# A change to a kernel

A Trainium2 kernel in raw Bass. Each change is traced through the code before it is run; then its result is given, and at the end why.

## The inputs

From the reference program:

~~~python
D_MODEL = 1024
BATCH = 1
SEQ = 256
DEPTH = 1
RET_HEADS = 8
RET_DK = 64
RET_DV = 128
DN_HEADS = 8
DN_DK = 128
DN_DV = 128
CHUNK = 128
SHORT_CONV = 4
FFN_CONV = 3
D_FF = 2816
ROPE_BASE = 10000.0
EPS = 1e-6
GN_EPS = 1e-5
RET_QK = RET_HEADS * RET_DK
RET_V = RET_HEADS * RET_DV
DN_QK = DN_HEADS * DN_DK
DN_V = DN_HEADS * DN_DV
SPLITS = (RET_QK, RET_QK, RET_V, RET_V, DN_QK, DN_QK, DN_V, DN_V, DN_HEADS, DN_HEADS, D_MODEL, D_MODEL)
D_IN = sum(SPLITS)
DN_CONV_CH = 2 * DN_QK + DN_V
DEPTH_2 = 2
N_META = 16
N_MIXERS = 2
EXPAND = 2
D_INNER = EXPAND * D_MODEL
RMS_EPS = 1e-6
N_RWKV_LAYERS = (DEPTH_2 + 1) // 2
N_MLA_LAYERS = DEPTH_2 // 2
RWKV_HEAD = 64
RWKV_HEADS = D_INNER // RWKV_HEAD
DECAY_LORA = 64
AAA_LORA = 64
RWKV_WIDTHS = (D_INNER, D_INNER, D_INNER, D_INNER, DECAY_LORA, AAA_LORA)
N_LERP = len(RWKV_WIDTHS)
RWKV_IN = sum(RWKV_WIDTHS)
GN_EPS_2 = 64e-5
MLA_HEADS = 16
QK_NOPE = 128
QK_ROPE = 64
V_HEAD = 128
Q_LORA = 512
KV_LORA = 256
Q_BLOCK = 128
def setup_inputs(seed=0):
    out = dict(first_inputs(seed))
    for name, value in second_inputs(seed + 1).items():
        if name != "x":
            out[name + "_2"] = value
    return out
def setup_inputs(seed=0):
    import zlib
    import numpy as np
    out = dict(_drawn_inputs(seed))
    spreads = {}
    factors = {'ffn_conv_b': 3.617,
     'rwkv_k_k_2': 3.21,
     'rwkv_ln_w_2': 2.977,
     'mla_q_norm_2': 5.043,
     'mla_kv_norm_2': 3.786,
     'rwkv_ln_b_2': 3.705}
    for name, (base, spread) in spreads.items():
        noise = np.random.default_rng([zlib.crc32(name.encode()), seed]).standard_normal(out[name].shape)
        drawn = base * np.exp(spread * noise) if base else spread * noise
        out[name] = __import__('jax').numpy.asarray(drawn.astype(out[name].dtype))
    for name, factor in factors.items():
        out[name] = (out[name] * factor).astype(out[name].dtype)
    return out
~~~

## The kernel

This version passes the check below. Parts that the changes do not touch are left out, as marked.

~~~python
from contextlib import ExitStack
import numpy as np
import concourse.bass as bass
from concourse import mybir
F32 = mybir.dt.float32
ALU = mybir.AluOpType
ACT = mybir.ActivationFunctionType
AX_X = mybir.AxisListType.X
P = 128
D = 1024
DT = D // P
T1 = 256
META = 16
T2 = T1 + META
H1 = 8
CH = 128
DFF = 2816
FT = DFF // P
# ... lines 19 to 26 stand in the diff
LEVELS = 7
EPS = 1e-6
GN_EPS = 1e-5
# ... lines 30 to 37 stand in the diff
RW_G, RW_WLO = 3 * INNER, 4 * INNER
MLA_CKV, MLA_ROPE, MLA_G = 512, 768, 832
# ... lines 40 to 90 left out
def constants():
# ... lines 92 to 103 left out
    for l in range(LEVELS):
        s = 1 << l
        lv[l] = ((i // s) % 2 == 1) & ((j // s) == (i // s) - 1)
    out["levels"] = lv.transpose(1, 0, 2).reshape(P, -1)
    sel = np.zeros((P, H1, P))
# ... lines 109 to 119 stand in the diff
    ang = (np.arange(T2, dtype=f)[None, :] * inv[lane % 32][:, None]).astype(f).astype(np.float64)
    sign = np.where(lane < 32, -1.0, 1.0)[:, None]
    out["cos"], out["sin"] = np.cos(ang), np.sin(ang) * sign
    neg = -3.0e38
    m = np.zeros((P, 384))
# ... lines 125 to 143 left out
def build(nc, xT, metaT, wstream, vecs, consts, decays, wdbda, wlora, outT):
    ctx = ExitStack()
    with ctx:
        def sb(name, shape):
            return ctx.enter_context(nc.sbuf_tensor(name, shape, F32))
        sems = {}
        def S(name):
            if name not in sems:
                sems[name] = ctx.enter_context(nc.semaphore(name))
            return sems[name]
        loaded = [S(f"weights_loaded{i}") for i in range(SLOTS)]
        ring = sb("ring", [P, SLOTS * CB * P])
        h = sb("h", [P, DT, T2])
        u = sb("u", [P, DT, T2])
        vec = sb("vec", [P, NVEC])
        con = sb("con", [P, NCONST])
# ... lines 160 to 170 stand in the diff
            elif len(dims) == 3:
                v = v.rearrange("p (a b c) -> p a b c", a=dims[0], b=dims[1])
            elif len(dims) == 4:
                v = v.rearrange("p (a b c d) -> p a b c d", a=dims[0], b=dims[1], c=dims[2])
            taken[0] = at + n
            return v
# ... lines 177 to 213 left out
        down = area(taken[0], 8, T1)
        xs = area(0, 4, DT, T2)
# ... lines 216 to 237 stand in the diff
        ckvn = area(taken[0], 2, T2)
        kr = area(taken[0], 2, T2)
# ... lines 240 to 248 left out
        bank = [ctx.enter_context(nc.psum_tensor(f"bank{i}", [P, 512], F32)) for i in range(8)]
        def C(name, n=P, rows_=P):
            return con[0:rows_, COFF[name]:COFF[name] + n]
        def V(name, t, rows_=P):
            return vec[0:rows_, VOFF[name] + t:VOFF[name] + t + 1]
        def eps_col(i):
# ... lines 255 to 260 stand in the diff
        block = ctx.enter_context(nc.Block())
        outputs = gemm_sizes()
        starts = np.cumsum([0] + outputs)
        assert starts[-1] == NBLOCKS, (starts[-1], NBLOCKS)
        last_reader = [int(np.searchsorted(starts, min((c + 1) * CB, NBLOCKS), side="left")) for c in range(NCHUNKS)]
# ... lines 266 to 268 left out
        def _(sp):
            sp.dma_start(h[:, :, META:], xT).then_inc(S("x_loaded"), 16)
            sp.dma_start(vec[:, :], vecs).then_inc(S("vec_loaded"), 16)
            sp.dma_start(con[:, :], consts).then_inc(S("con_loaded"), 16)
            for c in range(NCHUNKS):
                if c >= SLOTS:
                    sp.wait_ge(S("proj_done"), order_ids[last_reader[c - SLOTS] - 1])
                sp.dma_start(ring[:, (c % SLOTS) * CB * P:(c % SLOTS + 1) * CB * P], wstream[c])\
                  .then_inc(loaded[c % SLOTS], 16)
# ... lines 278 to 281 left out
            sp.dma_start(outT, h[:, :, META:]).then_inc(S("out_stored"), 16)
            sp.wait_ge(S("out_stored"), 16)
        @block.tensor
        def _(pe):
# ... lines 286 to 288 left out
            def weights(width=1):
                b = blk[0]
                c = b // CB
                if c > seen[0]:
                    seen[0] = c
                    pe.wait_ge(loaded[c % SLOTS], 16 * (c // SLOTS + 1))
                at = (b % (CB * SLOTS)) * P
                blk[0] += width
                return ring[:, at:at + width * P]
            def free_bank():
                if pn[0] >= 2:
                    pe.wait_ge(S("proj_taken"), pn[0] - 1)
# ... lines 301 to 381 left out
                ins = nc.tensor.matmul(bank[3][:, 8 * j:8 * j + 8], rows[0:8, r, c * CH:(c + 1) * CH], C("ident", 8, 8),
                                       start=True, stop=True)
            ins.then_inc(S("cols_done"), 1)
            pe.wait_ge(S("l2_done"), 8)
            for g in range(4):
# ... lines 387 to 401 left out
                        nc.tensor.matmul(bank[6][:, m * P:(m + 1) * P], conv[:, 16 + hd, t], C("ident"), start=True, stop=True)
                        ins = nc.tensor.matmul(bank[7][:, m * P:(m + 1) * P], conv[:, hd, t], C("ident"), start=True, stop=True)
# ... lines 404 to 407 left out
                    ins = nc.tensor.matmul(bank[3][:, m * P:(m + 1) * P], AMd[:, 0, m, :], C("ident"), start=True, stop=True)
# ... lines 409 to 446 left out
                nc.tensor.matmul(bank[6][:, :], C("mean128"), sq2, start=True, stop=True).then_inc(S("dn_var"), 1)
# ... lines 448 to 465 left out
            pe.wait_ge(S("lerped"), 1)
# ... lines 467 to 474 left out
            def lora(j, p):
                b = free_bank()
                r = slice(64 * j, 64 * j + 64)
# ... lines 478 to 573 stand in the diff
            norm(DT, T2)
            pe.wait_ge(S("u_ready"), 3)
# ... lines 576 to 580 left out
            pe.wait_ge(S("proj_taken"), pn[0])
            nc.tensor.matmul(bank[3][:, 0:T2], C("perm"), kr[:, 0, :], start=True, stop=True).then_inc(S("kr_swapped"), 1)
# ... lines 583 to 594 left out
            def swap_q(hd):
                pe.wait_ge(S("proj_taken"), raw_ready[hd])
# ... lines 597 to 601 left out
            for hd in range(AH):
# ... lines 603 to 605 left out
                pe.wait_ge(S("proj_taken"), in_ready[hd])
# ... lines 607 to 623 left out
                    ins = nc.tensor.matmul(o, src, C("ident", n, n), start=True, stop=True)
# ... lines 625 to 639 left out
        def _(act):
            taken_n = [0]
            chain = [0]
            def link(ins):
                chain[0] += 1
                ins.then_inc(S("act_chain"), 1)
                act.wait_ge(S("act_chain"), chain[0])
# ... lines 647 to 716 left out
            for g in range(4):
# ... lines 718 to 726 left out
                for i in range(2):
# ... lines 728 to 732 left out
                    ins = nc.scalar.activation(kbg[:, i, :], bank[7][:, (2 * i + 1) * P:(2 * i + 2) * P], ACT.Copy,
                                               scale=cols[:, 40 + hd:41 + hd])
# ... lines 735 to 740 left out
                nc.scalar.activation(vn0, bank[2][:, 256:512], ACT.Copy).then_inc(S("dn_wv_taken"), 1)
                act.wait_ge(S("dn_s"), g + 1)
                nc.scalar.activation(S1, bank[3][:, 0:256], ACT.Copy).then_inc(S("dn_s_taken"), 1)
                act.wait_ge(S("dn_v1"), g + 1)
                nc.scalar.activation(vn1, bank[4][:, 0:256], ACT.Copy).then_inc(S("dn_v1_taken"), 1)
                act.wait_ge(S("dn_o"), g + 1)
                nc.scalar.activation(sq2, bank[5][:, :], ACT.Square).then_inc(S("dn_o_sq"), 1)
                act.wait_ge(S("dn_var"), g + 1)
                nc.scalar.activation(rn2, bank[6][:, :], ACT.Sqrt, bias=eps_col(0)).then_inc(S("dn_sd"), 1)
# ... lines 750 to 777 left out
            act.wait_ge(S("proj_done"), order_ids[taken_n[0]])
            i = taken_n[0]
            taken_n[0] += 1
# ... lines 781 to 789 stand in the diff
                    take(g, ACT.Sigmoid, n=T2, bias=V("rwkv_a0_2", p))
                elif j == 5:
# ... lines 792 to 837 stand in the diff
            act.wait_ge(S("proj_taken"), taken_n[0])
# ... lines 839 to 846 left out
            act.wait_ge(S("proj_taken"), taken_n[0])
# ... lines 848 to 863 left out
            for hd in range(AH):
# ... lines 865 to 870 left out
                nc.scalar.activation(pr2[0:META, pb, :], pr2[0:META, pb, :], ACT.Exp, scale=SCALE_A, bias=nm[0:META, pb, 5:6],
                                     accum_out=nm[0:META, pb, 8:9]).then_inc(S("at_exp"), 1)
                act.wait_ge(S("at_pT"), hd + 1)
                nc.scalar.activation(pT[:, pb, 0:416], bank[6][:, 0:416], ACT.Copy)
                nc.scalar.activation(pT[0:META, pb, 416:432], bank[6][0:META, 416:432], ACT.Copy).then_inc(S("at_pT_taken"), 1)
# ... lines 876 to 880 left out
        def _(dve):
            chain = [0]
            V_ = nc.vector
            def link(ins):
                chain[0] += 1
                ins.then_inc(S("dve_chain"), 1)
                dve.wait_ge(S("dve_chain"), chain[0])
# ... lines 888 to 903 left out
            for s, first in enumerate((8, 0, 16)):
                dve.wait_ge(S("proj_taken"), 12 + 8 * (s + 1))
                for tap in (3, 0, 1, 2):
                    for b in range(8):
                        w = V("dn_conv_w", tap * 24 + first + b)
                        src, dst = raw[:, 8 * s + b, tap:tap + T1], conv[:, 8 * s + b, :]
# ... lines 910 to 1014 left out
            V_.tensor_tensor(h[:, :, META:], h[:, :, META:], conv[:, 0:8, :], ALU.add).then_inc(S("h_ready"), 1)
# ... lines 1016 to 1019 left out
            for m in range(FT + 1):
                if m < FT:
                    s = 2 * (m % 2)
                    dve.wait_ge(S("proj_taken"), 92 + 2 * m + 2)
# ... lines 1024 to 1026 left out
                    for tap in (2, 0, 1):
                        for j in range(2):
                            w = V("ffn_conv_w", tap * 44 + j * FT + m)
                            src, dst = up[:, s + j, tap:tap + T1], upc[:, s + j, :]
# ... lines 1031 to 1043 left out
            dve.wait_ge(S("proj_taken"), n0 + 8)
            V_.tensor_tensor(h[:, :, META:], h[:, :, META:], down, ALU.add).then_inc(S("h_ready"), 1)
# ... lines 1046 to 1048 left out
            norm([u[:, t, :] for t in range(DT)], [h[:, t, :] for t in range(DT)],
                 [V("norm_pre_2", t) for t in range(DT)], T2, None)
            V_.tensor_scalar(dx[:, :, 0:1], u[:, :, 0:1], -1.0, None, ALU.mult)
            link(V_.tensor_tensor(dx[:, :, 1:], u[:, :, 0:T2 - 1], u[:, :, 1:], ALU.subtract))
            for row, dst in ((4, xs_wa[:, 0]), (5, xs_wa[:, 1]), (1, xs[:, 0]), (0, xs[:, 1]), (2, xs[:, 2]), (3, xs[:, 3])):
                for t in range(DT):
# ... lines 1055 to 1125 stand in the diff
                     [V("norm_post_2", 8 * layer + t) for t in range(DT)], T2, None)
                V_.tensor_tensor(h[:, :, :], h[:, :, :], mo, ALU.add).then_inc(S(out_signal), 1)
# ... lines 1128 to 1139 left out
            V_.tensor_tensor(kr[:, 1, :], kr[:, 1, :], kr[:, 0, :], ALU.add).then_inc(S("kr_ready"), 1)
            def rotate_q(hd):
# ... lines 1142 to 1145 left out
                V_.tensor_tensor(q[:, 2, :], q[:, 1, :], q[:, 0, :], ALU.add).then_inc(S("qr_ready"), 1)
            rotate_q(0)
            for hd in range(AH):
# ... lines 1149 to 1155 left out
                V_.tensor_tensor(pr2[0:META, pb, :], bank[4][0:META, 0:T2], C("amask2", T2, META), ALU.add).then_inc(S("at_masked"), 1)
# ... lines 1157 to 1161 left out
                V_.tensor_scalar(nm[0:META, pb, 5:6], nm[0:META, pb, 2:3], -SCALE_A, None, ALU.mult).then_inc(S("at_max"), 1)
# ... lines 1163 to 1167 left out
                V_.tensor_scalar(pr2[0:META, pb, :], pr2[0:META, pb, :], nm[0:META, pb, 11:12], None, ALU.mult).then_inc(S("at_probs"), 1)
# ... lines 1169 to 1174 left out
        def _(pool):
            for g in range(4):
                pool.wait_ge(S("dn_A"), g + 1)
                for l in range(LEVELS):
                    if l >= 2:
                        pool.wait_ge(S("dn_y"), 6 * g + l - 2) if l >= 3 else pool.wait_ge(S("dn_step"), 7 * g + 1)
                    elif g >= 1:
# ... lines 1182 to 1193 stand in the diff
    n += [DT]
    for p in range(PAIRS):
# ... lines 1196 to 1202 left out
def kernel(**inputs):
# ... lines 1204 to 1208 left out
    for b, (w, r0, pieces) in enumerate(weight_order()):
        at = 0
# ... lines 1211 to 1240 left out
~~~

## The check

Each version is built for the chip and then run in the instruction-level simulator with its race detector on. The run must end, and the outputs must be finite and agree with the reference within bounds. A version can fail by a data race, a semaphore race, a deadlock, NaN or inf, wrong values, a read of memory that it has not written, or a refusal by the build. The simulator fills memory that was never written with NaN and refuses most reads of bytes that still belong to an earlier tile.

## Change 1, to the kernel above

~~~diff
--- before.py
+++ after.py
@@ -19,8 +19,7 @@
 RH = 32
 RN = 64
 PAIRS = RH // 2
-RC = 68
-NRC = T2 // RC
+RCH = [(0, META), (META, CH), (META + CH, CH)]
 INNER = 2048
 IT = INNER // P
 AH = 16
@@ -30,8 +29,9 @@
 GN_EPS_2 = 64e-5
 DECAY_C = float(np.exp(-0.5))
 SCALE_A = float(192 ** -0.5)
+ARENA = 29870
 CB = 16
-SLOTS = 8
+SLOTS = 7
 SPLITS = (512, 512, 1024, 1024, 1024, 1024, 1024, 1024, 8, 8, 1024, 1024)
 OFF = [int(v) for v in np.cumsum((0,) + SPLITS)]
 O_RQ, O_RK, O_RV, O_RG, O_DQ, O_DK, O_DV, O_DZ, O_DB, O_DA, O_GR, O_GD = OFF[:12]
@@ -109,11 +109,14 @@
     for h in range(H1):
         sel[h, h] = 1
     out["sel"] = sel.reshape(P, -1)
-    st, ca = (i > j)[:RC, :RC], (i >= j)[:RC, :RC]
-    m1, m2 = np.zeros((P, 2, RC)), np.zeros((P, 2, RC))
-    m1[:RC, 0], m1[:RC, 1], m2[:RC, 0], m2[:RC, 1] = st, -1.0 * ca, st, ca
-    out["mask_bk"] = np.concatenate([m1.reshape(P, -1), m2.reshape(P, -1)], axis=1)
-    out["reset"] = np.broadcast_to((np.arange(T2) % RC != 0) * 1.0, (P, T2))
+    for name, n in (("mask_rw", P), ("mask_rw0", META)):
+        m = np.zeros((P, 4, n))
+        m[:n, 0] = m[:n, 2] = (i > j)[:n, :n]
+        m[:n, 3] = (i >= j)[:n, :n]
+        m[:, 1] = -m[:, 3]
+        out[name] = m.reshape(P, -1)
+    starts = [t for t, _ in RCH]
+    out["reset"] = np.broadcast_to(~np.isin(np.arange(T2), starts) * 1.0, (P, T2))
     out["eps"] = np.broadcast_to(np.array([EPS, GN_EPS, GN_EPS_2]), (P, 3))
     inv = (f(10000.0) ** (-np.arange(0, 64, 2, dtype=f) / f(64))).astype(f)
     lane = np.arange(P) % 64
@@ -160,11 +163,11 @@
         sq = sb("sq", [P, DT, T2])
         sd = sb("sd", [P, T2])
         rs = sb("rs", [P, T2])
-        arena = sb("arena", [P, 27500])
+        arena = sb("arena", [P, ARENA])
         taken = [0]
         def area(at, *dims):
             n = int(np.prod(dims))
-            assert at + n <= 27500, (at, n)
+            assert at + n <= ARENA, (at, n)
             v = arena[:, at:at + n]
             if len(dims) == 2:
                 v = v.rearrange("p (a b) -> p a b", a=dims[0])
@@ -216,22 +219,33 @@
         dx = area(8704, DT, T2)
         xs_wa = area(8704 + 2176, 2, DT, T2)
         yo = area(8704, PAIRS, T2)
-        lo = area(8704 + 6528, T2)
+        cs, dd, Wc, kk2, sdk, kp = [area(13056 + i * T2, T2) for i in range(6)]
+        Wi, Wp, tk, kkn = cs, dd, kk2, sdk
+        lo = area(15232, T2)
+        gin = area(taken[0], 2, 6, T2)
         wl = area(taken[0], INNER)
-        gin = area(taken[0], 2, 6, T2)
-        f_off = taken[0]
-        cs, dd, Wc, Wi, Wp, kk2, sdk, kkn, kp, tk = [area(f_off + i * T2, T2) for i in range(10)]
-        ar = area(taken[0], 2, T2)
+        ar = area(taken[0], 2, 2, T2)
         bk = area(taken[0], 2, T2)
-        GG = area(taken[0], NRC, 2, 4 * RC)
-        AMr = area(f_off, 8, RC)
-        AMr2 = area(f_off + 5 * T2, 8, RC)
+        GG = area(taken[0], 2, 4, 4 * P)
+        G0 = area(taken[0], 2, 2, 4 * META)
+        tok = area(taken[0], 2, 3, 3, P)
+        bonv = area(taken[0], 2, T2)
+        sqr, sdn = rs[:, :], sd[:, :]
+        mids, fcol = area(taken[0], 2), area(taken[0], 2, 2)
         sqf = sq[:, :, :].rearrange("p a b -> p (a b)")
         uf = u[:, :, :].rearrange("p a b -> p (a b)")
-        Tr, Ur, Yr = [sqf[:, i * 8 * RC:(i + 1) * 8 * RC].rearrange("p (a b) -> p a b", a=8) for i in range(3)]
-        Zs, nSA, S0 = [sqf[:, 24 * RC + i * P:24 * RC + (i + 1) * P] for i in range(3)]
-        tok = uf[:, 0:NRC * 3 * P].rearrange("p (a b c) -> p a b c", a=NRC, b=3)
-        bon, ys = [uf[:, NRC * 3 * P + i * T2:NRC * 3 * P + (i + 1) * T2] for i in range(2)]
+        def four(flat, at):
+            return flat[:, at:at + 4 * P].rearrange("p (a b) -> p a b", a=4)
+        Ur = [four(uf, 0), four(uf, 512)]
+        Tr = four(uf, 1024)
+        Yr = [four(uf, 1536), four(sqf, 0)]
+        AMr = [four(sqf, 512), four(sqf, 1024)]
+        Zs, nSA = sqf[:, 1536:1664], sqf[:, 1664:1792]
+        S0 = uf[:, 2048:2176]
+        ys = sqf[:, 1792:1792 + T2]
+        T0, Y0, = [area(taken[0], 2, META) for _ in range(2)]
+        U0 = [area(taken[0], 2, META) for _ in range(2)]
+        AM0 = [area(taken[0], 2, META) for _ in range(2)]
         cq = area(0, 4, T2)
         ckv = area(taken[0], 2, T2)
         cqn = area(taken[0], 4, T2)
@@ -255,6 +269,10 @@
             return con[:, COFF["eps"] + i:COFF["eps"] + i + 1]
         levels = con[:, COFF["levels"]:COFF["levels"] + LEVELS * P].rearrange("p (l n) -> p l n", l=LEVELS)
         sel = con[:, COFF["sel"]:COFF["sel"] + H1 * P].rearrange("p (l n) -> p l n", l=H1)
+        def parts(ap, l, odd):
+            return ap.rearrange("p m (b e s) -> p m b e s", e=2, s=1 << l)[:, :, :, odd, :]
+        def packed(ap, l):
+            return ap.rearrange("p (m b s) -> p m b s", m=4, s=1 << l)
         def over(ap, n):
             r, c = ap.shape
             return ap.unsqueeze(1).to_broadcast([r, n, c])
@@ -478,96 +496,155 @@
                 nc.tensor.matmul(b[:, 0:T2], wl[r, p * P:(p + 1) * P], lo[r, :], start=True, stop=True)\
                     .then_inc(S("proj_done"), 1)
             def rwkv_project(p, j):
-                if j == 0 and p >= 1:
-                    pass
+                if p >= PAIRS:
+                    return
                 if j < 2:
                     lora(j, p)
                 else:
                     project(lambda k: xs[:, j - 2, k, :], DT, T2)
+            def grams(p, c):
+                t0, n = RCH[c]
+                t = slice(t0, t0 + n)
+                banks = ((5, 6), (2, 3), (4, 7))[c]
+                for i in range(2):
+                    for j in range(2):
+                        r = slice(64 * j, 64 * j + 64)
+                        ins = nc.tensor.matmul(bank[banks[j]][0:n, i * 2 * n:(i + 1) * 2 * n], bk[r, i, t], ar[r, p % 2, :, t],
+                                               start=True, stop=True)
+                ins.then_inc(S("rw_grams"), 1)
+            def to_tokens(p, c, b):
+                t0, n = RCH[c]
+                for j, src in enumerate((gin[:, p % 2, 4, :], bk[:, 1, :], bk[:, 0, :])):
+                    ins = nc.tensor.transpose(bank[b][0:n, j * P:(j + 1) * P], src[:, t0:t0 + n], C("ident"))
+                ins.then_inc(S("rw_toks"), 1)
+            def gram_of(p, c, j, i):
+                n = RCH[c][1]
+                g = G0[0:n, p % 2, j, :] if c == 0 else GG[:, p % 2, 2 * (c - 1) + j, :]
+                return g[:, i * n:(i + 1) * n]
+            def chain_z(p, c):
+                t0, n = RCH[c]
+                t = slice(t0, t0 + n)
+                if c >= 1:
+                    pe.wait_ge(S("rw_state_taken"), 2 * p + c)
+                    nc.tensor.matmul(bank[5][0:n, 0:P], ar[:, p % 2, 0, t], S0, start=True, stop=False)
+                for j in range(2):
+                    f = slice(64 * j, 64 * j + 64)
+                    ins = nc.tensor.matmul(bank[5][0:n, f], gram_of(p, c, j, 2), tok[0:n, p % 2, c, 0, f],
+                                           start=c == 0, stop=c == 0 or j == 1)
+                ins.then_inc(S("rw_z"), 1)
+                if c >= 1:
+                    nc.tensor.matmul(bank[7][:, t], S0, ar[:, p % 2, 1, t], start=True, stop=False).then_inc(S("rw_s0_read"), 1)
+            def chain_sa(p, c):
+                n = RCH[c][1]
+                pe.wait_ge(S("rw_z_taken"), 3 * p + c + 1)
+                for j in range(2):
+                    f = slice(64 * j, 64 * j + 64)
+                    inv = U0[p % 2][0:n, j, :] if c == 0 else Ur[p % 2][:, 2 * (c - 1) + j, :]
+                    ins = nc.tensor.matmul(bank[6][0:n, f], inv, Zs[0:n, f], start=True, stop=True)
+                ins.then_inc(S("rw_sa"), 1)
+            def chain_y(p, c):
+                t0, n = RCH[c]
+                t = slice(t0, t0 + n)
+                pe.wait_ge(S("rw_sa_taken"), 3 * p + c + 1)
+                if c < 2:
+                    nc.tensor.matmul(bank[5][:, 0:P], tok[0:n, p % 2, c, 1, :], tok[0:n, p % 2, c, 0, :], start=True, stop=False)
+                    nc.tensor.matmul(bank[5][:, 0:P], tok[0:n, p % 2, c, 2, :], nSA[0:n, :], start=False, stop=True)\
+                        .then_inc(S("rw_state"), 1)
+                for j in range(2):
+                    f = slice(64 * j, 64 * j + 64)
+                    nc.tensor.matmul(bank[7][f, t], nSA[0:n, f], gram_of(p, c, j, 1), start=c == 0, stop=False)
+                    ins = nc.tensor.matmul(bank[7][f, t], tok[0:n, p % 2, c, 0, f], gram_of(p, c, j, 3), start=False, stop=True)
+                ins.then_inc(S("rw_yc"), 1)
+            def center(p):
+                pe.wait_ge(S("rw_ys"), p + 1)
+                nc.tensor.matmul(bank[5][:, 0:T2], C("center64"), ys, start=True, stop=True).then_inc(S("rw_centered"), 1)
+            def variance(p):
+                pe.wait_ge(S("rw_sq"), p + 1)
+                nc.tensor.matmul(bank[6][:, 0:T2], C("mean64"), sqr, start=True, stop=True).then_inc(S("rw_var"), 1)
             pe.wait_ge(S("proj_taken"), pn[0])
             pe.wait_ge(S("wl_loaded"), 16)
-            for j in range(6):
+            for j in range(5):
                 rwkv_project(0, j)
             for p in range(PAIRS):
                 pe.wait_ge(S("rw_kk2"), p + 1)
                 nc.tensor.matmul(bank[2][:, 0:T2], C("ones64"), kk2, start=True, stop=True).then_inc(S("rw_kksum"), 1)
+                if p >= 2:
+                    variance(p - 2)
+                rwkv_project(p, 5)
+                for j in range(3):
+                    rwkv_project(p + 1, j)
                 pe.wait_ge(S("rw_feats"), p + 1)
-                nc.tensor.matmul(bank[2][:, 0:T2], C("ones64"), tk, start=True, stop=True).then_inc(S("rw_bonus"), 1)
-                vcur = gin[:, p % 2, 4, :]
-                for c in range(NRC):
-                    t = slice(c * RC, (c + 1) * RC)
-                    if c >= 1:
-                        pe.wait_ge(S("rw_grams_taken"), 4 * p + c)
-                    for i in range(2):
-                        for j in range(2):
-                            r = slice(64 * j, 64 * j + 64)
-                            ins = nc.tensor.matmul(bank[3 + j][0:RC, i * 2 * RC:(i + 1) * 2 * RC], bk[r, i, t], ar[r, :, t],
-                                                   start=True, stop=True)
-                    ins.then_inc(S("rw_grams"), 1)
-                    if c >= 1:
-                        pe.wait_ge(S("rw_toks_taken"), 4 * p + c)
-                    for j, src in enumerate((vcur, bk[:, 1, :], bk[:, 0, :])):
-                        ins = nc.tensor.matmul(bank[7][0:RC, j * P:(j + 1) * P], src[:, t], C("ident"), start=True, stop=True)
-                    ins.then_inc(S("rw_toks"), 1)
+                if p >= 2:
+                    pe.wait_ge(S("rw_pair_done"), p - 1)
+                nc.tensor.matmul(bank[3][:, 0:T2], C("ones64"), tk, start=True, stop=True).then_inc(S("rw_bonus"), 1)
+                grams(p, 0)
+                pe.wait_ge(S("rw_bonus_taken"), p + 1)
+                grams(p, 1)
+                grams(p, 2)
+                pe.wait_ge(S("rw_grams_taken"), 3 * p + 1)
+                to_tokens(p, 1, 5)
+                to_tokens(p, 2, 6)
+                pe.wait_ge(S("rw_toks_taken"), 3 * p + 1)
+                to_tokens(p, 0, 5)
+                am, T, U, Y = AMr, Tr, Ur[p % 2], Yr
                 pe.wait_ge(S("rw_mask"), 7 * p + 1)
-                pe.wait_ge(S("rw_grams_taken"), 4 * p + 4)
-                for m in range(8):
-                    ins = nc.tensor.matmul(bank[5 + m // 4][0:RC, (m % 4) * RC:(m % 4 + 1) * RC], AMr[0:RC, m, :],
-                                           C("ident", RC, RC), start=True, stop=True)
+                pe.wait_ge(S("rw_grams_taken"), 3 * p + 3)
+                for m in range(4):
+                    nc.tensor.transpose(bank[2][:, m * P:(m + 1) * P], am[0][:, m, :], C("ident"))
+                for j in range(2):
+                    ins = nc.tensor.transpose(bank[3][0:META, j * META:(j + 1) * META], AM0[0][0:META, j, :], C("ident", META, META))
                 ins.then_inc(S("rw_first"), 1)
                 for l in range(1, LEVELS):
+                    short = l < 4
                     pe.wait_ge(S("rw_mask"), 7 * p + l + 1)
                     pe.wait_ge(S("rw_step"), 7 * p + l)
-                    am = (AMr, AMr2)[l % 2]
-                    for m in range(8):
-                        ins = nc.tensor.matmul(bank[3 + m // 4][0:RC, (m % 4) * RC:(m % 4 + 1) * RC], am[0:RC, m, :],
-                                               Tr[0:RC, m, :], start=True, stop=True)
+                    for m in range(4):
+                        ins = nc.tensor.matmul(bank[2][:, m * 64:(m + 1) * 64], am[l % 2][:, m, :],
+                                               parts(T[:, m:m + 1, :], l, 0)[:, 0], start=True, stop=True)
+                    if short:
+                        for j in range(2):
+                            ins = nc.tensor.matmul(bank[2][0:META, 256 + j * META:256 + (j + 1) * META], AM0[l % 2][0:META, j, :],
+                                                   T0[0:META, j, :], start=True, stop=True)
                     ins.then_inc(S("rw_y"), 1)
-                    if p + 1 < PAIRS:
-                        rwkv_project(p + 1, l - 1)
+                    if l == 1:
+                        pe.wait_ge(S("rw_toks_taken"), 3 * p + 3)
+                    if p >= 1:
+                        (chain_z, chain_y)[(l - 1) % 2](p - 1, (l - 1) // 2)
                     pe.wait_ge(S("rw_y_taken"), 6 * p + l)
                     if l < LEVELS - 1:
-                        for m in range(8):
-                            nc.tensor.matmul(bank[5 + m // 4][0:RC, (m % 4) * RC:(m % 4 + 1) * RC], Ur[0:RC, m, :],
-                                             Yr[0:RC, m, :], start=True, stop=True)
-                    for m in range(8):
-                        ins = nc.tensor.matmul(bank[3 + m // 4][0:RC, (m % 4) * RC:(m % 4 + 1) * RC], Yr[0:RC, m, :],
-                                               Ur[0:RC, m, :], start=True, stop=True)
+                        for m in range(4):
+                            nc.tensor.matmul(bank[3][:, m * 64:(m + 1) * 64], U[:, m, :],
+                                             parts(Y[l % 2][:, m:m + 1, :], l, 0)[:, 0], start=True, stop=True)
+                        if short:
+                            for j in range(2):
+                                nc.tensor.matmul(bank[3][0:META, 256 + j * META:256 + (j + 1) * META], U0[p % 2][0:META, j, :],
+                                                 Y0[0:META, j, :], start=True, stop=True)
+                    for m in range(4):
+                        ins = nc.tensor.matmul(bank[4][:, m * 64:(m + 1) * 64], Y[l % 2][:, m, :],
+                                               parts(U[:, m:m + 1, :], l, 1)[:, 0], start=True, stop=True)
+                    if short:
+                        for j in range(2):
+                            ins = nc.tensor.matmul(bank[4][0:META, 256 + j * META:256 + (j + 1) * META], Y0[0:META, j, :],
+                                                   U0[p % 2][0:META, j, :], start=True, stop=True)
                     ins.then_inc(S("rw_delta"), 1)
-                pe.wait_ge(S("rw_step"), 7 * p + 7)
-                pe.wait_ge(S("rw_toks_taken"), 4 * p + 4)
-                for c in range(NRC):
-                    t = slice(c * RC, (c + 1) * RC)
-                    if c >= 1:
-                        pe.wait_ge(S("rw_state_taken"), 3 * p + c)
-                        nc.tensor.matmul(bank[7][:, t], S0, ar[:, 1, t], start=True, stop=False)
-                        nc.tensor.matmul(bank[5][0:RC, 0:P], ar[:, 0, t], S0, start=True, stop=False)
-                    for j in range(2):
-                        f = slice(64 * j, 64 * j + 64)
-                        ins = nc.tensor.matmul(bank[5][0:RC, f], GG[0:RC, c, j, 2 * RC:3 * RC], tok[0:RC, c, 0, f],
-                                               start=c == 0, stop=c == 0 or j == 1)
-                    ins.then_inc(S("rw_z"), 1)
-                    pe.wait_ge(S("rw_z_taken"), 4 * p + c + 1)
-                    for j in range(2):
-                        f = slice(64 * j, 64 * j + 64)
-                        ins = nc.tensor.matmul(bank[6][0:RC, f], Ur[0:RC, 2 * c + j, :], Zs[0:RC, f], start=True, stop=True)
-                    ins.then_inc(S("rw_sa"), 1)
-                    pe.wait_ge(S("rw_sa_taken"), 4 * p + c + 1)
-                    if c < NRC - 1:
-                        nc.tensor.matmul(bank[3][:, 0:P], tok[0:RC, c, 1, :], tok[0:RC, c, 0, :], start=True, stop=False)
-                        nc.tensor.matmul(bank[3][:, 0:P], tok[0:RC, c, 2, :], nSA[0:RC, :], start=False, stop=True)\
-                            .then_inc(S("rw_state"), 1)
-                    for j in range(2):
-                        f = slice(64 * j, 64 * j + 64)
-                        nc.tensor.matmul(bank[7][f, t], nSA[0:RC, f], GG[0:RC, c, j, RC:2 * RC], start=c == 0, stop=False)
-                        ins = nc.tensor.matmul(bank[7][f, t], tok[0:RC, c, 0, f], GG[0:RC, c, j, 3 * RC:4 * RC], start=False,
-                                               stop=True)
-                    ins.then_inc(S("rw_yc"), 1)
-                pe.wait_ge(S("rw_ys"), p + 1)
-                nc.tensor.matmul(bank[3][:, 0:T2], C("center64"), ys, start=True, stop=True).then_inc(S("rw_centered"), 1)
-                pe.wait_ge(S("rw_sq"), p + 1)
-                nc.tensor.matmul(bank[4][:, 0:T2], C("mean64"), kk2, start=True, stop=True).then_inc(S("rw_var"), 1)
-                pe.wait_ge(S("rw_pair_done"), p + 1)
+                    if p >= 1 and l % 2 == 1:
+                        chain_sa(p - 1, (l - 1) // 2)
+                    if l == 2:
+                        rwkv_project(p + 1, 3)
+                    if l == 4:
+                        rwkv_project(p + 1, 4)
+                if p >= 1:
+                    center(p - 1)
+            pe.wait_ge(S("rw_step"), 7 * PAIRS)
+            variance(PAIRS - 2)
+            pe.wait_ge(S("rw_pair_done"), PAIRS - 1)
+            for c in range(3):
+                chain_z(PAIRS - 1, c)
+                chain_sa(PAIRS - 1, c)
+                chain_y(PAIRS - 1, c)
+            center(PAIRS - 1)
+            variance(PAIRS - 1)
+            pe.wait_ge(S("rw_pair_done"), PAIRS)
             for _m in range(8):
                 project(lambda k: yo[:, k, :], IT, T2)
             norm(DT, T2)
@@ -781,9 +858,12 @@
             nc.scalar.activation(lo[0:64, :], bank[i % 2][0:64, 0:T2], ACT.Tanh)
             nc.scalar.activation(lo[64:128, :], bank[i % 2][64:128, 0:T2], ACT.Copy).then_inc(S("proj_taken"), 1)
             def take_rwkv(p, j):
+                if p >= PAIRS:
+                    return
                 g = gin[:, p % 2, j, :]
                 if j == 0 and p >= 2:
-                    act.wait_ge(S("rw_pair_done"), p - 1)
+                    act.wait_ge(S("rw_toks_taken"), 3 * p - 3)
+                    act.wait_ge(S("rw_bonus_taken"), p - 1)
                 if j == 0:
                     take(g, ACT.Sigmoid, n=T2, bias=V("rwkv_w0_2", p))
                 elif j == 1:
@@ -792,46 +872,88 @@
                     take(g, ACT.Silu, n=T2)
                 else:
                     take(g, n=T2)
-            for j in range(6):
+            k_taken = {}
+            def chain_z(p, c):
+                n = RCH[c][1]
+                act.wait_ge(S("rw_z"), 3 * p + c + 1)
+                nc.scalar.activation(Zs[0:n, :], bank[5][0:n, 0:P], ACT.Copy).then_inc(S("rw_z_taken"), 1)
+            def chain_sa(p, c):
+                n = RCH[c][1]
+                act.wait_ge(S("rw_sa"), 3 * p + c + 1)
+                if c >= 1 or p >= 1:
+                    act.wait_ge(S("rw_yc"), 3 * p + c)
+                nc.scalar.activation(nSA[0:n, :], bank[6][0:n, 0:P], ACT.Copy).then_inc(S("rw_sa_taken"), 1)
+            def take_ys(p):
+                act.wait_ge(S("rw_yc"), 3 * p + 3)
+                if p >= 1:
+                    act.wait_ge(S("rw_centered"), p)
+                nc.scalar.activation(ys, bank[7][:, 0:T2], ACT.Copy).then_inc(S("rw_ys"), 1)
+            def square(p):
+                act.wait_ge(S("rw_centered"), p + 1)
+                if p >= 1:
+                    act.wait_ge(S("rw_var"), p)
+                nc.scalar.activation(sqr, bank[5][:, 0:T2], ACT.Square).then_inc(S("rw_sq"), 1)
+            def deviation(p):
+                act.wait_ge(S("rw_var"), p + 1)
+                if p >= 1:
+                    act.wait_ge(S("rw_pair_done"), p)
+                nc.scalar.activation(sdn, bank[6][:, 0:T2], ACT.Sqrt, bias=eps_col(2)).then_inc(S("rw_sd"), 1)
+            for j in range(5):
                 take_rwkv(0, j)
+                if j == 2:
+                    k_taken[0] = taken_n[0]
             for p in range(PAIRS):
                 g = gin[:, p % 2]
-                act.wait_ge(S("proj_taken"), taken_n[0])
+                act.wait_ge(S("proj_taken"), k_taken[p])
                 if p >= 1:
-                    act.wait_ge(S("rw_pair_done"), p)
+                    act.wait_ge(S("rw_bonus"), p)
                 nc.scalar.activation(kk2, g[:, 2, :], ACT.Square, scale=V("rwkv_k_k_2", p)).then_inc(S("rw_kk2"), 1)
+                if p >= 2:
+                    square(p - 2)
+                act.wait_ge(S("rw_cs"), p + 1)
+                link(nc.scalar.activation(Wc, cs, ACT.Exp, scale=-DECAY_C))
+                nc.scalar.activation(Wi, cs, ACT.Exp, scale=DECAY_C)
+                nc.scalar.activation(fcol[:, p % 2], fcol[:, p % 2], ACT.Exp, scale=-DECAY_C)
+                nc.scalar.activation(Wp, dd, ACT.Exp, scale=-DECAY_C).then_inc(S("rw_w"), 1)
                 act.wait_ge(S("rw_kksum"), p + 1)
                 nc.scalar.activation(sdk, bank[2][:, 0:T2], ACT.Sqrt).then_inc(S("rw_kksd"), 1)
-                act.wait_ge(S("rw_cs"), p + 1)
-                nc.scalar.activation(Wc, cs, ACT.Exp, scale=-DECAY_C)
-                nc.scalar.activation(Wi, cs, ACT.Exp, scale=DECAY_C)
-                nc.scalar.activation(Wp, dd, ACT.Exp, scale=-DECAY_C).then_inc(S("rw_w"), 1)
-                act.wait_ge(S("rw_bonus"), p + 1)
-                nc.scalar.activation(bon, bank[2][:, 0:T2], ACT.Copy).then_inc(S("rw_bonus_taken"), 1)
-                for c in range(NRC):
-                    act.wait_ge(S("rw_toks"), 4 * p + c + 1)
-                    nc.scalar.activation(tok[0:RC, c, 0:2, :], bank[7][0:RC, 0:256], ACT.Copy)
-                    nc.scalar.activation(tok[0:RC, c, 2, :], bank[7][0:RC, 256:384], ACT.Copy, scale=-1.0)\
+                if p >= 2:
+                    deviation(p - 2)
+                take_rwkv(p, 5)
+                for j in range(3):
+                    take_rwkv(p + 1, j)
+                k_taken[p + 1] = taken_n[0]
+                for i, c in enumerate((1, 2, 0)):
+                    n = RCH[c][1]
+                    act.wait_ge(S("rw_toks"), 3 * p + i + 1)
+                    b = bank[(5, 6, 5)[i]]
+                    nc.scalar.activation(tok[0:n, p % 2, c, 0:2, :], b[0:n, 0:256], ACT.Copy)
+                    nc.scalar.activation(tok[0:n, p % 2, c, 2, :], b[0:n, 256:384], ACT.Copy, scale=-1.0)\
                         .then_inc(S("rw_toks_taken"), 1)
                 for l in range(1, LEVELS):
                     act.wait_ge(S("rw_y"), 6 * p + l)
-                    nc.scalar.activation(Yr[0:RC, 0:4, :], bank[3][0:RC, 0:4 * RC], ACT.Copy)
-                    nc.scalar.activation(Yr[0:RC, 4:8, :], bank[4][0:RC, 0:4 * RC], ACT.Copy).then_inc(S("rw_y_taken"), 1)
-                    if p + 1 < PAIRS:
-                        take_rwkv(p + 1, l - 1)
-                for c in range(NRC):
-                    act.wait_ge(S("rw_z"), 4 * p + c + 1)
-                    nc.scalar.activation(Zs[0:RC, :], bank[5][0:RC, 0:P], ACT.Copy).then_inc(S("rw_z_taken"), 1)
-                    act.wait_ge(S("rw_sa"), 4 * p + c + 1)
-                    if c >= 1:
-                        act.wait_ge(S("rw_yc"), 4 * p + c)
-                    nc.scalar.activation(nSA[0:RC, :], bank[6][0:RC, 0:P], ACT.Copy).then_inc(S("rw_sa_taken"), 1)
-                act.wait_ge(S("rw_yc"), 4 * p + 4)
-                nc.scalar.activation(ys, bank[7][:, 0:T2], ACT.Copy).then_inc(S("rw_ys"), 1)
-                act.wait_ge(S("rw_centered"), p + 1)
-                nc.scalar.activation(kk2, bank[3][:, 0:T2], ACT.Square).then_inc(S("rw_sq"), 1)
-                act.wait_ge(S("rw_var"), p + 1)
-                nc.scalar.activation(sdk, bank[4][:, 0:T2], ACT.Sqrt, bias=eps_col(2)).then_inc(S("rw_sd"), 1)
+                    act.wait_ge(S("rw_y_zero"), 6 * p + l)
+                    if l < 4:
+                        nc.scalar.activation(Y0[0:META].rearrange("p a b -> p (a b)"), bank[2][0:META, 256:288], ACT.Copy)
+                    nc.scalar.activation(parts(Yr[l % 2], l, 0), packed(bank[2][:, 0:256], l), ACT.Copy).then_inc(S("rw_y_taken"), 1)
+                    if p >= 1:
+                        if l % 2 == 1:
+                            chain_z(p - 1, (l - 1) // 2)
+                            chain_sa(p - 1, (l - 1) // 2)
+                    if l == 2:
+                        take_rwkv(p + 1, 3)
+                    if l == 4:
+                        take_rwkv(p + 1, 4)
+                if p >= 1:
+                    take_ys(p - 1)
+            square(PAIRS - 2)
+            deviation(PAIRS - 2)
+            for c in range(3):
+                chain_z(PAIRS - 1, c)
+                chain_sa(PAIRS - 1, c)
+            take_ys(PAIRS - 1)
+            square(PAIRS - 1)
+            deviation(PAIRS - 1)
             act.wait_ge(S("rw_pair_done"), PAIRS)
             for b in range(8):
                 take(mo[:, b, :], n=T2)
@@ -1055,71 +1177,84 @@
                     ins = V_.scalar_tensor_tensor(out=dst[:, t, :], in0=dx[:, t, :], scalar=V("rwkv_mu_2", row * 8 + t),
                                                   in1=u[:, t, :], op0=ALU.mult, op1=ALU.add)
             ins.then_inc(S("lerped"), 1)
-            link(V_.memset(S0, 0.0))
+            dve.wait_ge(S("lerped"), 1)
             p0 = n0 + 8 + 1
+            def finish(p):
+                dve.wait_ge(S("rw_sd"), p + 1)
+                link(V_.reciprocal(sdn, sdn))
+                link(V_.scalar_tensor_tensor(out=sdn, in0=bank[5][:, 0:T2], scalar=V("rwkv_ln_w_2", p), in1=sdn, op0=ALU.mult, op1=ALU.mult))
+                link(V_.scalar_tensor_tensor(out=sdn, in0=sdn, scalar=V("rwkv_ln_b_2", p), in1=bonv[:, p % 2, :], op0=ALU.add, op1=ALU.add))
+                V_.tensor_tensor(yo[:, p, :], sdn, gin[:, p % 2, 5, :], ALU.mult).then_inc(S("rw_pair_done"), 1)
+            def chain_state(p, c):
+                dve.wait_ge(S("rw_state"), 2 * p + c + 1)
+                if c == 1:
+                    link(V_.tensor_tensor(S0, S0, bank[5][:, 0:P], ALU.add))
+                elif p >= 1:
+                    dve.wait_ge(S("rw_s0_read"), 2 * p)
+                V_.scalar_tensor_tensor(out=S0, in0=S0 if c else bank[5][:, 0:P], scalar=fcol[:, p % 2, c:c + 1], in1=C("ones64"),
+                                        op0=ALU.mult, op1=ALU.mult).then_inc(S("rw_state_taken"), 1)
             for p in range(PAIRS):
                 sg, a, k, r, v, g = [gin[:, p % 2, j, :] for j in range(6)]
-                dve.wait_ge(S("proj_taken"), p0 + 6 * p + 6)
+                dve.wait_ge(S("proj_taken"), p0 + 6 * p + 5)
                 link(V_.tensor_tensor_scan(cs, C("reset", T2), sg, 0.0, ALU.mult, ALU.add))
+                link(V_.tensor_copy(mids, cs[:, META + 63:META + 63 + CH + 1:CH]))
+                long_cs = cs[:, META:].rearrange("p (c t) -> p c t", c=2)
+                link(V_.tensor_tensor(long_cs, long_cs, mids.unsqueeze(2).to_broadcast([P, 2, CH]), ALU.subtract))
+                V_.tensor_tensor(fcol[:, p % 2], cs[:, META - 1:META + CH:CH], mids, ALU.add)
                 V_.tensor_tensor(dd, cs, sg, ALU.subtract).then_inc(S("rw_cs"), 1)
                 link(V_.tensor_scalar(kp, a, 1.0, V("rwkv_k_a_2", p), ALU.subtract, ALU.mult))
                 link(V_.scalar_tensor_tensor(out=kp, in0=kp, scalar=1.0, in1=k, op0=ALU.add, op1=ALU.mult))
                 dve.wait_ge(S("rw_kksd"), p + 1)
+                V_.scalar_tensor_tensor(out=tk, in0=r, scalar=V("rwkv_r_k_2", p), in1=kp, op0=ALU.mult, op1=ALU.mult)
                 link(V_.tensor_scalar(kkn, sdk, 1e-12, None, ALU.max))
                 link(V_.reciprocal(kkn, kkn))
                 link(V_.scalar_tensor_tensor(out=kkn, in0=k, scalar=V("rwkv_k_k_2", p), in1=kkn, op0=ALU.mult, op1=ALU.mult))
                 dve.wait_ge(S("rw_w"), p + 1)
-                V_.tensor_tensor(ar[:, 0, :], kkn, Wp, ALU.mult)
-                V_.tensor_tensor(ar[:, 1, :], r, Wc, ALU.mult)
-                V_.tensor_tensor(bk[:, 1, :], kp, Wi, ALU.mult)
-                link(V_.tensor_tensor(bk[:, 0, :], kkn, a, ALU.mult))
-                V_.tensor_tensor(bk[:, 0, :], bk[:, 0, :], Wi, ALU.mult)
-                V_.scalar_tensor_tensor(out=tk, in0=r, scalar=V("rwkv_r_k_2", p), in1=kp, op0=ALU.mult, op1=ALU.mult)\
-                    .then_inc(S("rw_feats"), 1)
-                for c in range(NRC):
-                    dve.wait_ge(S("rw_grams"), 4 * p + c + 1)
+                V_.tensor_tensor(bk[:, 0, :], kkn, a, ALU.mult)
+                V_.tensor_tensor(ar[:, p % 2, 0, :], kkn, Wp, ALU.mult)
+                V_.tensor_tensor(ar[:, p % 2, 1, :], r, Wc, ALU.mult)
+                link(V_.tensor_tensor(bk[:, 1, :], kp, Wi, ALU.mult))
+                V_.tensor_tensor(bk[:, 0, :], bk[:, 0, :], Wi, ALU.mult).then_inc(S("rw_feats"), 1)
+                if p >= 2:
+                    finish(p - 2)
+                dve.wait_ge(S("rw_bonus"), p + 1)
+                V_.tensor_tensor(bonv[:, p % 2, :], bank[3][:, 0:T2], v, ALU.mult).then_inc(S("rw_bonus_taken"), 1)
+                for c in range(3):
+                    n = RCH[c][1]
+                    dve.wait_ge(S("rw_grams"), 3 * p + c + 1)
                     for j in range(2):
-                        ins = V_.tensor_tensor(GG[0:RC, c, j, :], bank[3 + j][0:RC, 0:4 * RC], C("mask_bk", 4 * RC, RC), ALU.mult)
+                        if c == 0:
+                            ins = V_.tensor_tensor(G0[0:n, p % 2, j, :], bank[5 + j][0:n, 0:4 * n], C("mask_rw0", 4 * n, n), ALU.mult)
+                        else:
+                            b = ((2, 3), (4, 7))[c - 1][j]
+                            ins = V_.tensor_tensor(GG[:, p % 2, 2 * (c - 1) + j, :], bank[b][:, :], C("mask_rw", 4 * P), ALU.mult)
                     ins.then_inc(S("rw_grams_taken"), 1)
-                idr = over(C("ident", RC, RC), 8)
+                U = Ur[p % 2]
                 dve.wait_ge(S("rw_mask"), 7 * p + 1)
-                V_.tensor_tensor(Ur[0:RC], idr, AMr[0:RC], ALU.subtract)
+                V_.tensor_tensor(U, over(C("ident"), 4), AMr[0], ALU.subtract)
+                id0 = over(C("ident", META, META), 2)
+                V_.tensor_tensor(U0[p % 2][0:META], id0, AM0[0][0:META], ALU.subtract)
                 dve.wait_ge(S("rw_first"), p + 1)
-                for q in range(2):
-                    ins = V_.tensor_tensor(Tr[0:RC, 4 * q:4 * q + 4], idr[:, 0:4], bank[5 + q][0:RC, 0:4 * RC].rearrange("p (a b) -> p a b", a=4), ALU.subtract)
-                ins.then_inc(S("rw_step"), 1)
+                V_.tensor_tensor(T0[0:META], id0, bank[3][0:META, 0:2 * META].rearrange("p (a b) -> p a b", a=2), ALU.subtract)
+                V_.tensor_tensor(Tr, over(C("ident"), 4), bank[2][:, :].rearrange("p (a b) -> p a b", a=4), ALU.subtract)\
+                    .then_inc(S("rw_step"), 1)
                 dve.wait_ge(S("rw_step"), 7 * p + 1)
                 for l in range(1, LEVELS):
                     dve.wait_ge(S("rw_delta"), 6 * p + l)
-                    for M, b in (((Tr, 5), (Ur, 3)) if l < LEVELS - 1 else ((Ur, 3),)):
-                        for q in range(2):
-                            m4 = M[0:RC, 4 * q:4 * q + 4]
-                            ins = V_.tensor_tensor(m4, m4, bank[b + q][0:RC, 0:4 * RC].rearrange("p (a b) -> p a b", a=4), ALU.subtract)
-                    ins.then_inc(S("rw_step"), 1)
+                    if l < 4:
+                        for M, b in ((T0, 3), (U0[p % 2], 4)):
+                            V_.tensor_tensor(M[0:META], M[0:META], bank[b][0:META, 256:256 + 2 * META].rearrange("p (a b) -> p a b", a=2),
+                                             ALU.subtract)
+                    if l < LEVELS - 1:
+                        V_.tensor_tensor(parts(Tr, l, 0), parts(Tr, l, 0), packed(bank[3][:, 0:256], l), ALU.subtract)
+                    V_.tensor_tensor(parts(U, l, 1), parts(U, l, 1), packed(bank[4][:, 0:256], l), ALU.subtract).then_inc(S("rw_step"), 1)
+                    if p >= 1 and l in (2, 4):
+                        chain_state(p - 1, l // 2 - 1)
                     dve.wait_ge(S("rw_step"), 7 * p + 1 + l)
-                for c in range(NRC - 1):
-                    dve.wait_ge(S("rw_state"), 3 * p + c + 1)
-                    end = (c + 1) * RC - 1
-                    for j in range(2):
-                        r2 = slice(64 * j, 64 * j + 64)
-                        if c == 0:
-                            pass
-                        else:
-                            ins = V_.tensor_tensor(S0[r2, r2], S0[r2, r2], bank[3][r2, r2], ALU.add)
-                    if c > 0:
-                        link(ins)
-                    for j in range(2):
-                        r2 = slice(64 * j, 64 * j + 64)
-                        src = bank[3] if c == 0 else S0
-                        ins = V_.tensor_scalar(S0[r2, r2], src[r2, r2], Wc[r2, end:end + 1], None, ALU.mult)
-                    ins.then_inc(S("rw_state_taken"), 1)
-                    dve.wait_ge(S("rw_state_taken"), 3 * p + c + 1)
-                dve.wait_ge(S("rw_sd"), p + 1)
-                link(V_.reciprocal(sdk, sdk))
-                link(V_.scalar_tensor_tensor(out=kkn, in0=bank[3][:, 0:T2], scalar=V("rwkv_ln_w_2", p), in1=sdk, op0=ALU.mult, op1=ALU.mult))
-                link(V_.tensor_tensor(kp, bon, v, ALU.mult))
-                link(V_.scalar_tensor_tensor(out=kp, in0=kkn, scalar=V("rwkv_ln_b_2", p), in1=kp, op0=ALU.add, op1=ALU.add))
-                V_.tensor_tensor(yo[:, p, :], kp, g, ALU.mult).then_inc(S("rw_pair_done"), 1)
+            finish(PAIRS - 2)
+            for c in range(2):
+                chain_state(PAIRS - 1, c)
+            finish(PAIRS - 1)
             n1 = p0 + 6 * PAIRS
             def post(layer, out_signal):
                 norm([mo[:, t, :] for t in range(DT)], [mo[:, t, :] for t in range(DT)],
@@ -1182,12 +1317,20 @@
                         pool.wait_ge(S("dn_out"), g)
                     nc.gpsimd.tensor_tensor(AMd[:, l % 2], ATd, over(levels[:, l, :], 4), ALU.mult).then_inc(S("dn_mask"), 1)
             for p in range(PAIRS):
-                pool.wait_ge(S("rw_grams_taken"), 4 * p + 4)
+                pool.wait_ge(S("rw_grams_taken"), 3 * p + 3)
                 for l in range(LEVELS):
-                    if l >= 2:
-                        pool.wait_ge(S("rw_y"), 6 * p + l - 2) if l >= 3 else pool.wait_ge(S("rw_step"), 7 * p + 1)
-                    nc.gpsimd.tensor_tensor((AMr, AMr2)[l % 2][0:RC], GG[0:RC, :, :, 0:RC].rearrange("p c j t -> p (c j) t"),
-                                            over(levels[0:RC, l, 0:RC], 8), ALU.mult).then_inc(S("rw_mask"), 1)
+                    if l == 2:
+                        pool.wait_ge(S("rw_step"), 7 * p + 1)
+                    if l >= 3:
+                        pool.wait_ge(S("rw_y"), 6 * p + l - 2)
+                    if l < 4:
+                        nc.gpsimd.tensor_tensor(AM0[l % 2][0:META], G0[0:META, p % 2, :, 0:META],
+                                                over(levels[0:META, l, 0:META], 2), ALU.mult)
+                    nc.gpsimd.tensor_tensor(AMr[l % 2], GG[:, p % 2, :, 0:P], over(levels[:, l, :], 4), ALU.mult).then_inc(S("rw_mask"), 1)
+                    if l >= 1:
+                        if l >= 3:
+                            pool.wait_ge(S("rw_delta"), 6 * p + l - 2)
+                        nc.gpsimd.memset(parts(Yr[l % 2], l, 1), 0.0).then_inc(S("rw_y_zero"), 1)
 DN_SCALE = 128 ** -0.5
 def gemm_sizes():
     n = [DT] * 8 + [0, 4 * DT] * 2 + [DT] * 56 + [DT] * 24 + [DT] * (2 * FT) + [FT] * 8
~~~

### Trace

**Step 1. Hunks in order.**
- Constants: RC=68 becomes `RCH` = (0,16),(16,128),(144,128). ARENA is 29870 and SLOTS is 7.
- Masks: `mask_rw` (4×128) and `mask_rw0` (4×16) replace `mask_bk`; `reset` is zero at 0, 16 and 144.
- Areas: cs..kp move to 13056, with Wi=cs, Wp=dd, tk=kk2, kkn=sdk. gin, ar, GG, G0, tok, bonv, Ur, U0 and fcol are indexed by p%2. Some buffers live in u, sq, rs and sd.
- Helpers: `parts` and `packed`.
- PE: grams, tokens and half-width level products run for pair p, with the chain of pair p-1 between them. `center(p-1)` ends trip p, and `variance(p-2)` sits in trip p. Banks 2 to 7 are reassigned.
- ACT: `take_rwkv` gets new waits; `square`, `deviation`, `take_ys` and chain copies are added.
- DVE: mids/fcol, `finish(p-2)` and `chain_state` are added, and the S0 memset is removed.
- Pool: AM0 masks and Yr memsets with `rw_y_zero`.

**Step 2. Space.** After `lo` at 15232, taken is 15504. Then gin 3264 → 18768, wl 2048 → 20816, ar 1088 → 21904, bk 544 → 22448, GG 4096 → 26544, G0 256 → 26800, tok 2304 → 29104, bonv 544 → 29648, mids and fcol 6 → 29654, T0/Y0 64 → 29718, U0 64 → 29782, AM0 64 → 29846. This is under 29870. In SBUF the arena adds 9480 B and the ring gives back 8192 B. `con` grows by 576-272=304 words, 1216 B, so the net growth is 2504 B. NVEC is left out, so the full total cannot be formed.

**Step 3. Weight stream.** Is the project order still the stream order? Trips give (0,0..4), then (0,5),(1,0),(1,1),(1,2),(1,3),(1,4), then (1,5). Pair-major order is kept and p=16 returns at once. The ring has 112 blocks. `weights` waits only for chunk `b // CB`, so a wide read must already stay inside one chunk, and the wrap falls on a chunk edge.

**Step 4. Decay columns.** `mids` reads cs[79] and cs[207]. `cs[:, META - 1:META + CH:CH]` gives 15 and 143. fcol[0]=cs15+mid1 and fcol[1]=(cs143-mid1)+mid2, which are the state rescalings between chunks. With sg at most 1, exponents reach about 38.8 per factor, so masked products near e^77.6 remain finite for moderate features. S0 needs no memset: c=0 writes all of it as bank 5 × fcol × `ones64`.

**Step 5. Level algebra.** A level matrix couples odd blocks to even ones, so Y has only even columns, T changes in even columns and U in odd ones. `parts(T,l,0)` supplies 64 columns per m, and `packed` views 256 PSUM columns as (4, 64/s, s). That is a partition dimension plus three free ones. The 16-token chunk needs levels 0 to 3 only, which is `l < 4`. Odd Y columns come from the Pool memset, and ACT waits for `rw_y_zero` 6p+l. The memset at l>=3 waits `rw_delta` 6p+l-2, the last read of that buffer. For l=1,2, `rw_grams_taken` 3p+3 comes after DVE has consumed every delta of pair p-1.

**Step 6. PSUM.** Trip p=2: grams(2,0) write banks 5 and 6. Are centered(0) and var(0) still being read there? `pe.wait_ge(S("rw_pair_done"), p - 1)` waits for 1, which finish(0) sets after reading bank 5. Bank 6 was read by deviation(0) before that. Bank 3 holds bonus and is rewritten only after `rw_bonus_taken`. Bank 7 gets grams(2,2), then chain_y(1,0) at l=2, after the PE's wait for `rw_grams_taken` 9. In bank 7 a later `start=True` clears bits but not data, as the Trainium skill's PSUM page says, so finished token columns survive.

**Step 7. Chain cycle.** p=1, l=1: PE issues z(0,0), then the delta, then sa(0,0). At l=2 chain_y(0,0) raises `rw_state` to 1. DVE takes it after its l=2 step and raises `rw_state_taken` to 1, which chain_z(0,1) awaits at l=3. No cycle appears. S0 is rewritten at c=1 after `rw_state` 2, which follows the PE's second S0 read; c=0 of the next pair waits `rw_s0_read`.

**Step 8. Feature buffers.** kk2 is rewritten after `rw_bonus` p, the last read of tk. sdk is rewritten after kksum(p), behind ACT's `rw_cs` p+1 wait, so DVE is past kkn of p-1. bk is rewritten after delta 6 of p-1, which PE issues after all its token transposes. ar, Ur and tok of p-2 were last read in trip p-1 up to chain_y(p-2,2), before that same delta.

**Step 9. gin, reused at p%2.** The readers of slots 0 to 4 for p-2 are DVE up to `rw_feats`, the token transposes, and bonv. `take_rwkv` at j=0 waits `rw_toks_taken` 3p-3 and `rw_bonus_taken` p-1, which cover those. Which wait covers slot 5?

The reader is in `finish`: `V_.tensor_tensor(yo[:, p, :], sdn, gin[:, p % 2, 5, :], ALU.mult).then_inc(S("rw_pair_done"), 1)`. In trip p it is called as `finish(p - 2)`, so it reads gin[:, p%2, 5].

The writer on ACT in trip p is `take_rwkv(p, 5)`, with `g = gin[:, p % 2, j, :]`: the same bytes. It directly follows `deviation(p - 2)`.

Numbers at p=2:
- ACT deviation(0) raises `rw_sd` to 1, then goes to take(2,5), which writes gin[:,0,5].
- DVE finish(0) waits `rw_sd` 1, then runs a reciprocal and two linked operations, then reads gin[:,0,5] and raises `rw_pair_done` to 1.

**Step 10. Is there any edge from finish(0) to take(2,5)?** Visible `take` code waits `proj_done`. The PE order is kksum(2), variance(0), `rwkv_project(p, 5)`; only later comes `pe.wait_ge(S("rw_pair_done"), p - 1)`. So project(2,5) does not wait for finish(0). The old wait `act.wait_ge(S("rw_pair_done"), p - 1)` was removed from the j=0 branch. Its replacements, toks 3 and bonus 1, were reached in trip 0. ACT's remaining `rw_pair_done` wait, in `deviation`, asks for p of its argument: for deviation(0) nothing, and for deviation(p-2) only p-2, never the finish in question. ACT's `rw_bonus` 2 wait comes from trip 1, and the `rw_cs`/`rw_bonus` signals of DVE and PE around it precede finish(0). The read and the overwrite are unordered.

Could timing hide it? The projection has eight matmuls and may take longer than the four DVE operations, but DVE must also finish its features first. No semaphore orders the pair on any schedule. If ACT came first, pair 0 would use the gate of pair 2.

**Step 11. The tail.** After trip 15 nothing takes pair 16, so slots of 14 and 15 survive. PE waits `rw_pair_done` 15 before chain_z(15,0) touches bank 5. The fault covers p=2 to 15.

**Step 12. Weighing.** The masks, banks, chain and aliases close on printed waits. The gate slot gin[:, p%2, 5] has a DVE reader and an ACT writer with no ordering, first at p=2. It precedes any output comparison, so the forecast is that the race detector reports a data race; wrong values would be the consequence if timing went badly.

Verdict before the run: it fails with a data race (chance of passing: 5 in 100).

### Result

The version failed with a data race.

~~~text
RaceCondition: Single-core race (core 0)
READ(arena) without proper synchronization with prior op WRITE(arena) which is Activation instruction #388, but this READ is only synchronized with Activation instructions through #387.
Prior Instruction I-8108 : ACT Activation wait:S[proj_done]>=163 out=[dt.float32@arena_set+16864:[[29870, 128], [1, 272]]] in=[dt.float32@bank0_set:[[512, 128], [1, 272]], 0, 1, 0] func=ActivationFunctionType.Silu  update:S[proj_taken]++1
Current Instruction I-10572 : DVE TensorTensor wait:S[dve_chain]>=123 out=[dt.float32@arena_set+8704:[[29870, 128], [1, 272]]] in=[dt.float32@sd_set:[[272, 128], [1, 272]], dt.float32@arena_set+16864:[[29870, 128], [1, 272]]] op=AluOpType.mult  update:S[rw_pair_done]++1
~~~

## Trying a fix

Steps 9 and 10 found it. The message's offset 16864 is 15504 + 5 * 272, gin[:, 0, 5]; the unordered prior WRITE, ACT #388, is take(2,5), and #387 is deviation(0), as far as `rw_sd` orders finish(0)'s read. ACT needs finish(p - 2)'s `rw_pair_done` before writing.

~~~diff
--- before.py
+++ after.py
@@ -920,4 +920,5 @@
                 if p >= 2:
                     deviation(p - 2)
+                    act.wait_ge(S("rw_pair_done"), p - 1)
                 take_rwkv(p, 5)
                 for j in range(3):
~~~

For p >= 2, take(p,5) now follows finish(p - 2), the last reader of that slot. The new risk is a deadlock: finish(p - 2) needs `rw_kksd`, `rw_w` and `rw_sd`, all raised by ACT before this wait, and variance(p - 2), `rw_kksum` and `rw_bonus` of earlier trips, all before PE's project(p,5). No cycle appears and no space is added. Later trips were never reached by the failed run, so a hidden fault in another reused buffer remains the main doubt. Chance of passing: 84 in 100.

The patched version passed the check.

The pass confirms the missing edge: with `act.wait_ge(S("rw_pair_done"), p - 1)` added the detector is quiet, though the patched version was not run on a chip. The patch cures the fault with a real order. It gives up overlap: `take_rwkv(p, 5)` and the ACT work behind it now wait for `finish(p - 2)`. A third gate slot would keep that overlap, but needs 272 words.

## Why change 1 failed

The rule, from the Trainium skill's architecture overview, is that engines run in parallel and synchronise only through semaphores. A signal on a compute instruction orders its waiter after that engine's compute up to it, and says nothing of the next instruction on that engine. On a chip too, pair 0 could therefore get pair 2's gate (not run).

Before the change, ACT's waits on `rw_pair_done` held back all six slots of pair p until pair p-2 had finished.

The trace in hindsight. The forecast was right. Steps 9 and 10 decided it: they name the slot, the pair p=2 and the missing edge, and the message gives exactly those two accesses.

One wording in step 10 is false: "ACT's remaining `rw_pair_done` wait, in `deviation`". A second one stands after the loop, `act.wait_ge(S("rw_pair_done"), PAIRS)`; it comes after every `take_rwkv` and changes nothing. Step 9's list of readers of slots 0 to 4 leaves one out: ACT itself reads slot 2 for `kk2`. That is the engine that also rewrites the slot, and PE waits for `rw_kk2` before the token transposes of that pair, so the `rw_toks_taken` wait covers this read too and the conclusion stands. The open question "Could timing hide it?" is settled for the failing run: the ACT write was met first.

The arena sum of step 2 recounts to 29846, and its start of 15504 for `gin` fits the printed offset. Step 3 does not need the left-out `weight_order`: the diff leaves it alone, and the earlier code took the projections in the same pair-major order. The doubts closed in steps 3 to 8 are supported by the pass of the patched version, as far as the simulator goes.

To carry over. When a software-pipelining change moves a pair's last read to a later trip, recheck each buffer that is reused: find the wait that orders the next writer after that moved read, especially where the change replaced a "pair done" wait by earlier signals.
